# A change to a kernel

A Trainium2 kernel in Tile for eight cores. Each change is traced through the code before it is run; then its result is given, and at the end why.

## The inputs

From the reference program:

~~~python
D_MODEL = 2048
BATCH = 1
SEQ = 256
DEPTH = 2
CHUNK = 64
N_MIXERS = 2
N_LAYERS_A = (DEPTH + 1) // 2
N_LAYERS_B = DEPTH // 2
HEAD_DIM = 64
N_Q_HEADS = D_MODEL // HEAD_DIM
N_KV_HEADS = max(4, N_Q_HEADS // 8)
GQA_GROUP = N_Q_HEADS // N_KV_HEADS
WINDOW = 128
WIN_CHUNKS = WINDOW // CHUNK
QKV_WIDTH = (N_Q_HEADS + 2 * N_KV_HEADS) * HEAD_DIM
SGU_CHUNK = 128
SGU_WIDTH = D_MODEL
SGU_GROUPS = 16
SGU_GROUP_DIM = SGU_WIDTH // SGU_GROUPS
D_FF = -(-8 * D_MODEL // (3 * 256)) * 256
N_MOD = 6
EPS = 1e-6
NEG_INF = -1e30
kernel_name = "hybrid_swa_sink_gmlp_adaln_trunk"
_drawn_inputs = setup_float32
def setup_float32(seed: int = 0) -> dict:
    key = jax.random.key(0)
    ks = jax.random.split(key, 20)
    f32 = jnp.float32
    D = D_MODEL
    T = SGU_CHUNK
    nrm = lambda k, shape, s: jax.random.normal(k, shape, f32) * s
    return {
        "x": nrm(ks[0], (BATCH, SEQ, D), 1.0),
        "c": nrm(ks[1], (BATCH, D), 1.0),
        "w_ada": nrm(ks[2], (DEPTH, D, N_MOD * D), 0.5 * D ** -0.5),
        "b_ada": nrm(ks[3], (DEPTH, N_MOD * D), 0.02),
        "attn_w_qkv": nrm(ks[4], (N_LAYERS_A, D, QKV_WIDTH), D ** -0.5),
        "attn_q_gain": 1.0 + nrm(ks[5], (N_LAYERS_A, HEAD_DIM), 0.05),
        "attn_k_gain": 1.0 + nrm(ks[6], (N_LAYERS_A, HEAD_DIM), 0.05),
        "attn_sinks": nrm(ks[7], (N_LAYERS_A, N_Q_HEADS), 0.5),
        "attn_w_o": nrm(ks[8], (N_LAYERS_A, N_Q_HEADS * HEAD_DIM, D), (N_Q_HEADS * HEAD_DIM) ** -0.5),
        "sgu_w_in": nrm(ks[9], (N_LAYERS_B, D, 2 * SGU_WIDTH), D ** -0.5),
        "sgu_v_gain": 1.0 + nrm(ks[10], (N_LAYERS_B, SGU_WIDTH), 0.05),
        "sgu_w_s": nrm(ks[11], (N_LAYERS_B, SGU_GROUPS, T, T), T ** -0.5),
        "sgu_b_s": 1.0 + nrm(ks[12], (N_LAYERS_B, SGU_GROUPS, T), 0.05),
        "sgu_w_out": nrm(ks[13], (N_LAYERS_B, SGU_WIDTH, D), SGU_WIDTH ** -0.5),
        "ffn_w_gate": nrm(ks[14], (DEPTH, D, D_FF), D ** -0.5),
        "ffn_w_up": nrm(ks[15], (DEPTH, D, D_FF), D ** -0.5),
        "ffn_w_down": nrm(ks[16], (DEPTH, D_FF, D), D_FF ** -0.5),
    }
def setup_float32(seed=0):
    import zlib
    import numpy as np
    out = dict(_drawn_inputs(seed))
    spreads = {}
    factors = {'attn_q_gain': 8.0,
     'attn_k_gain': 8.0,
     'attn_sinks': 8.0,
     'sgu_v_gain': 6.197,
     'sgu_b_s': 5.385}
    for name, (base, spread) in spreads.items():
        noise = np.random.default_rng([zlib.crc32(name.encode()), seed]).standard_normal(out[name].shape)
        drawn = base * np.exp(spread * noise) if base else spread * noise
        out[name] = __import__('jax').numpy.asarray(drawn.astype(out[name].dtype))
    for name, factor in factors.items():
        out[name] = (out[name] * factor).astype(out[name].dtype)
    return out
def setup_inputs():
    return {k: jnp.asarray(v).astype(jnp.bfloat16) for k, v in setup_float32(0).items()}
~~~

## The kernel

This version passes the check below. Lines that stand in the diff are not repeated here, as marked.

~~~python
import numpy as np
from concourse import mybir, bass
from concourse.masks import make_identity
R8 = ("core_a", "core_b", "hbm")
G = [list(range(8))]
BF = mybir.dt.bfloat16
F32 = mybir.dt.float32
AF = mybir.ActivationFunctionType
OP = mybir.AluOpType
AX = mybir.AxisListType
EPS = 1e-6
# ... lines 12 to 17 stand in the diff
        "sgu_w_s": (None, R8, None, None),
        "sgu_b_s": (None, R8, None),
        "sgu_w_out": (None, None, R8),
        "ffn_w_gate": (None, None, R8),
        "ffn_w_up": (None, None, R8),
        "ffn_w_down": (None, R8, None),
    }
def _tables():
    p = np.arange(128)
    q = (p % 64)[:, None].astype(np.float64)
    c = np.arange(128)[None, :]
    d1 = np.abs(q + 64 - c)
    d2 = np.where(c < 64, np.abs(q - c), np.abs(q + 64 - (c - 64)))
    dist = np.concatenate([d1, d2], axis=1).astype(np.float32)
    cols = np.arange(16)[None, :]
    head = 4 * (cols // 2) + 2 * (cols % 2) + (p // 64)[:, None]
    slopes = (-(2.0 ** (-8.0 * (head + 1) / 32))).astype(np.float32)
    return dist, slopes
def kernel(tc, ins, outs):
    nc = tc.nc
    out = outs[0]
    x = ins["x"]
    dist_np, slopes_np = _tables()
    dist_d = nc.inline_tensor(dist_np, name="dist_tab")
    slope_d = nc.inline_tensor(slopes_np, name="slope_tab")
    pools = []
    def pool(*a, **k):
        cm = tc.tile_pool(*a, **k)
        p = cm.__enter__()
        pools.append(cm)
        return p
    cst = pool(name="cst", bufs=1)
    act = pool(name="act", bufs=1)
    wk = pool(name="wk", bufs=2)
    wts = pool(name="wts", bufs=1)
    ps = pool(name="ps", bufs=8, space=bass.MemoryType.PSUM)
# ... lines 54 to 59 stand in the diff
        d = nc.sync.dma_start(out=o, in_=i)
        last.append(d)
        K = 3
        if len(last) > K:
            tc.add_manual_dep(
                d.ins, last[-1 - K].ins.name,
                mybir.DependencyInfo(mybir.DependencyClass.Sync, mybir.DependencyReason.DATA),
# ... lines 67 to 119 stand in the diff
    nc.scalar.dma_start(out=dist[:], in_=dist_d[:, :])
# ... lines 121 to 179 stand in the diff
    nc.gpsimd.memset(blk[:], 0.0)
    nc.gpsimd.memset(blk[0:64, 0:64], 1.0 / 64)
    nc.gpsimd.memset(blk[64:128, 64:128], 1.0 / 64)
    onesf = cst.tile([128, 128], F32, name="onesf")
    nc.gpsimd.memset(onesf[:], 1.0)
    mhalf = cst.tile([128, 1], F32, name="mhalf")
    nc.gpsimd.memset(mhalf[:], -0.5)
    epsb = cst.tile([128, 1], F32, name="epsb")
# ... lines 188 to 193 stand in the diff
    nc.vector.tensor_copy(out=cT[:], in_=b0[:, 0:16])
    b1 = bank(BF, "ba_ps")
    nc.tensor.transpose(b1[:, 0:24], ba_rows[:], ident[0:24, 0:24])
    baT = cst.tile([128, 24], F32, name="baT")
    nc.vector.tensor_copy(out=baT[:], in_=b1[:, 0:24])
    mod = {}
    def ada(l, m, dst=None):
        w = wada[l, m]
        acc = bank(name="ada_ps")
        for t in range(2):
            for k in range(16):
                nc.tensor.matmul(acc[:, t:t + 1], lhsT=w[:, k, 128 * t:128 * t + 128], rhs=cT[:, k:k + 1], start=(k == 0), stop=(k == 15))
        if dst is None:
            o = cst.tile([128, 2], F32, name=f"mod{l}{m}")[:]
        else:
            o = dst
        i = 2 * (6 * l + m)
        if m in (1, 4):
            nc.vector.scalar_tensor_tensor(out=o, in0=acc[:, 0:2], scalar=1.0, in1=baT[:, i:i + 2], op0=OP.add, op1=OP.add)
# ... lines 213 to 254 stand in the diff
    nc.vector.tensor_copy(out=sink[:], in_=sink_b[:])
    kb = act.tile([128, 256], BF, name="kb")
    kmid = act.tile([128, 128], BF, name="kmid")
# ... lines 258 to 291 stand in the diff
        keys = {0: kb[:, 0:64], 1: kb[:, 0:128], 2: kmid[:, :], 3: kb[:, 128:256]}
        for t in range(2):
            for nl in range(2):
                n = 2 * h + nl
                i = 2 * t + nl
                kk = keys[n]
                w = kk.shape[1]
                for hh in range(2):
                    pr = slice(64 * hh, 64 * hh + 64)
                    nc.tensor.matmul(sp[pr, 128 * i:128 * i + w], lhsT=q[pr, t, 64 * nl:64 * nl + 64], rhs=kk[pr, :], start=True, stop=True)
        for t in range(2):
            for nl in range(2):
                n = 2 * h + nl
                i = 2 * t + nl
                w = 64 if n == 0 else 128
                d0 = 128 if n in (0, 2) else 0
                if n == 0:
                    nc.gpsimd.memset(sb[:, i, 64:128], NEG)
                nc.vector.scalar_tensor_tensor(out=sb[:, i, 0:w], in0=dist[:, d0:d0 + w], scalar=slope[:, t:t + 1], in1=sp[:, 128 * i:128 * i + w], op0=OP.mult, op1=OP.add)
        mx = wk.tile([128, 4], F32, name="mx")
        nc.vector.reduce_max(out=mx[:], in_=sb[:], axis=AX.X)
        nm = wk.tile([128, 4], F32, name="nm")
        es = wk.tile([128, 4], F32, name="es")
        sm = wk.tile([128, 4], F32, name="sm")
        for t in range(2):
            nc.vector.tensor_scalar(out=nm[:, 2 * t:2 * t + 2], in0=mx[:, 2 * t:2 * t + 2], scalar1=sink[:, t:t + 1], scalar2=-1.0, op0=OP.max, op1=OP.mult)
        p = sb
        for i in range(4):
            nc.scalar.activation(out=p[:, i, :], in_=sb[:, i, :], func=AF.Exp, bias=nm[:, i:i + 1], accum_out=sm[:, i:i + 1])
        for t in range(2):
            nc.scalar.activation(out=es[:, 2 * t:2 * t + 2], in_=nm[:, 2 * t:2 * t + 2], func=AF.Exp, bias=sink[:, t:t + 1])
        nc.vector.tensor_tensor(out=sm[:], in0=sm[:], in1=es[:], op=OP.add)
        rc = wk.tile([128, 4], F32, name="rc")
        nc.vector.reciprocal(out=rc[:], in_=sm[:])
# ... lines 326 to 331 stand in the diff
        pT = wk.tile([128, 4, 128], BF, name="pT", tag="h1k", bufs=4)
        nc.vector.tensor_copy(out=pT[:].rearrange("p i q -> p (i q)"), in_=pt[:, 0:512])
        oa = bank(name="o_ps")
        vals = {0: vb[:, 0, :], 1: vb[:, 0, :], 2: vmid[:, :], 3: vb[:, 1, :]}
        for t in range(2):
            for nl in range(2):
                i = 2 * t + nl
                for hh in range(2):
                    nc.tensor.matmul(oa[64 * hh:64 * hh + 64, 128 * t + 64 * nl:128 * t + 64 * nl + 64], lhsT=vals[2 * h + nl], rhs=pT[:, i, 64 * hh:64 * hh + 64], start=True, stop=True)
        om = wk.tile([128, 256], BF, name="om", tag="om")
        nc.scalar.copy(out=om[:], in_=oa[:, 0:256])
        return om
    def gather(mine, name, n=256):
        g = big8(name)
        with tc.collective(replica_groups=G, shared_outs=[g[:]], sems=1) as cc:
            inc = cc.remote_dma_broadcast_einops(g[:, :, 0:n], mine, remote_sem=cc.sems[0], repeat="R p f -> S p R f")
            cc.wait_inc(cc.sems[0], inc, acquire=[g[:]])
        return g
    shm = {}
    def proj_res(h, w, g, gate):
        acc = bank(name="proj_ps")
        for t in range(2):
            for k in range(16):
                nc.tensor.matmul(acc[:, 128 * t:128 * t + 128], lhsT=w[:, k, 128 * t:128 * t + 128], rhs=g[:, k // 2, 128 * (k % 2):128 * (k % 2) + 128], start=(k == 0), stop=(k == 15))
        for t in range(2):
            nc.vector.scalar_tensor_tensor(out=resT[:, h, t, :], in0=acc[:, 128 * t:128 * t + 128], scalar=gate[:, t:t + 1], in1=resT[:, h, t, :], op0=OP.mult, op1=OP.add)
    def send_x(h, l, m_sh, m_sc):
        mine = wk.tile([128, 2, 130], BF, name="xs")
        for t in range(2):
            nc.scalar.activation(out=mine[:, t, 0:128], in_=resT[:, h, t, :], func=AF.Identity, scale=mod[l, m_sc][:, t:t + 1], bias=0.0)
        nc.gpsimd.tensor_copy(out=mine[:, :, 128], in_=mod[l, m_sh])
        nc.gpsimd.memset(mine[:, :, 129], 0.0)
        sq = wk.tile([128, 2, 128], BF, name="sqx", tag="sqx")
        nc.vector.tensor_tensor(out=sq[:], in0=resT[:, h, :, :], in1=resT[:, h, :, :], op=OP.mult)
        sp = bank(name="ssx_ps")
        for t in range(2):
            nc.tensor.matmul(sp[:, 0:1], lhsT=sq[:, t, :], rhs=ones[:, 0:1], start=(t == 0), stop=(t == 1))
        s0 = wk.tile([128, 1], F32, name="s0")
        nc.vector.tensor_copy(out=s0[:], in_=sp[:, 0:1])
        g = big8("xg")
        sa = act.tile([128, 8], F32, tag="sva", bufs=4, name="sa")
        with tc.collective(replica_groups=G, shared_outs=[g[:], sa[:]], sems=2) as cc:
            i2 = cc.remote_dma_broadcast_einops(sa[:].unsqueeze(2), s0[:], remote_sem=cc.sems[1], repeat="R p f -> S p R f")
# ... lines 375 to 380 stand in the diff
        nc.gpsimd.tensor_tensor(out=rs[:], in0=rs[:], in1=mhalf[:], op=OP.pow)
        dg = wk.tile([128, 128], F32, name="dg")
        nc.vector.tensor_scalar(out=dg[:], in0=ident[:], scalar1=rs[:], scalar2=None, op0=OP.mult)
        tp = bank(name="rs_ps")
# ... lines 385 to 415 stand in the diff
        nc.vector.tensor_tensor(out=t1[:], in0=acc[:, 0:128], in1=rsb[:], op=OP.mult)
# ... lines 417 to 422 stand in the diff
            for j in range(4):
                f = 4 * q + j
                for k in range(6):
                    nc.tensor.matmul(acc[:, 128 * j:128 * j + 128], lhsT=d[:, k, 128 * f:128 * f + 128], rhs=at[:, k, :], start=(k == 0), stop=(k == 5))
# ... lines 427 to 463 stand in the diff
        nc.tensor.transpose(bk[:, 128 * g:128 * g + 128], ws_sb[:, g, :], ident[:])
    nc.vector.tensor_copy(out=wsT[:].rearrange("p g t -> p (g t)"), in_=bk[:, 0:256])
# ... lines 466 to 538 stand in the diff
        for t in range(2):
            nc.tensor.transpose(ft[:, 128 * t:128 * t + 128], fb[:, t, :], ident[:])
        fm = wk.tile([128, 256], BF, name="fm", tag="vs")
# ... lines 542 to 546 stand in the diff
~~~

## The check

Each version is built for the chip and then run in the instruction-level simulator with its race detector on. The run must end, and the outputs must be finite and agree with the reference within bounds. A version can fail by a data race, a semaphore race, a deadlock, NaN or inf, wrong values, a read of memory that it has not written, or a refusal by the build. The simulator fills memory that was never written with NaN and refuses most reads of bytes that still belong to an earlier tile. Tile gives a tile its slot at its first write; tiles of one tag take their slots in the order in which the code first writes them, while other ready work may be reordered; a deadlock over slots is found when the kernel is built.

## Change 1, to the kernel above

~~~diff
--- before.py
+++ after.py
@@ -12,6 +12,7 @@
 NEG = -1e30
 def input_shard_spec():
     return {
+        "x": (None, None, R8),
         "attn_sinks": (None, R8),
         "attn_w_o": (None, None, R8),
         "sgu_v_gain": (None, R8),
@@ -54,6 +55,15 @@
     def bank(dtype=F32, name="bank"):
         n = 512 if dtype == F32 else 1024
         return ps.tile([128, n], dtype, tag="bank", name=name)
+    ctx = tc.manual_schedule(engines={mybir.EngineType.SP, mybir.EngineType.PE, mybir.EngineType.Activation})
+    ctx.__enter__()
+    c_sb = cst.tile([16, 128], BF, name="c_sb")
+    nc.scalar.dma_start(out=c_sb[:], in_=ins["c"][0, :].rearrange("(k p) -> k p", p=128))
+    xo = cst.tile([128, 2, 256], BF, name="xo")
+    nc.sync.dma_start(out=xo[:], in_=x[0, :, :].rearrange("(h p) f -> p h f", p=128))
+    nc.scalar.preload_act_table_set("silu_and_others")
+    ident = cst.tile([128, 128], BF, name="ident")
+    make_identity(nc, ident[:])
     pid = nc.sync.partition_id()
     last = []
     def wdma(o, i):
@@ -67,53 +77,41 @@
                 reason="bounded load backlog",
             )
         return d
-    c_sb = cst.tile([16, 128], BF, name="c_sb")
-    nc.scalar.dma_start(out=c_sb[:], in_=ins["c"][0, :].rearrange("(k p) -> k p", p=128))
-    ident = cst.tile([128, 128], BF, name="ident")
-    make_identity(nc, ident[:])
     def w8(name):
-        return wts.tile([128, 16, 256], BF, tag="w8", bufs=5, name=name)
+        return wts.tile([128, 16, 256], BF, tag="w8", bufs=6, name=name)
     def big(name):
-        return act.tile([128, 16, 130], BF, tag="big", bufs=6, name=name)
+        return act.tile([128, 16, 128], BF, tag="big", bufs=2, name=name)
     def big8(name):
-        return act.tile([128, 8, 260], BF, tag="big", bufs=6, name=name)
+        return act.tile([128, 8, 260], BF, tag="gat", bufs=4, name=name)
+    def load_half(t, c0, n, src, parts=2):
+        kk = 16 // parts
+        for q in range(parts):
+            wdma(t[:, kk * q:kk * q + kk, c0:c0 + n], src[128 * kk * q:128 * kk * (q + 1), :].rearrange("(k p) f -> p k f", p=128))
     wada = {}
     def load_ada(l, m):
         t = w8(f"ada{l}{m}")
-        for hf in range(2):
-            wdma(
-                t[:, 8 * hf:8 * hf + 8, :],
-                ins["w_ada"][l, 1024 * hf:1024 * hf + 1024, bass.ds(pid * 256 + m * 2048, 256)].rearrange("(k p) f -> p k f", p=128),
-            )
+        load_half(t, 0, 256, ins["w_ada"][l, :, bass.ds(pid * 256 + m * 2048, 256)])
         wada[l, m] = t
     ba_rows = cst.tile([24, 128], BF, name="ba_rows")
+    load_ada(0, 1)
     for l in range(2):
         nc.sync.dma_start(
             out=ba_rows[12 * l:12 * l + 12, :],
             in_=ins["b_ada"][l, :].rearrange("(m r f) -> r m f", m=6, r=8)[bass.ds(pid, 1)].rearrange("o m (t p) -> (o m) t p", p=128),
         )
-    load_ada(0, 1)
-    xr = []
-    for h in range(2):
-        t = big(f"xr{h}")[:].rearrange("p a b -> p (a b)")[:, 0:2048]
-        wdma(t, x[0, 128 * h:128 * h + 128, :])
-        xr.append(t)
     load_ada(0, 0)
     wq = w8("wq")
     wkv = w8("wkv")
     wq_src = ins["attn_w_qkv"][0]
-    for hf in range(2):
-        rows = slice(1024 * hf, 1024 * hf + 1024)
-        ks = slice(8 * hf, 8 * hf + 8)
-        wdma(wq[:, ks, :], wq_src[rows, bass.ds(pid * 256, 256)].rearrange("(k p) f -> p k f", p=128))
+    load_half(wq, 0, 256, wq_src[:, bass.ds(pid * 256, 256)])
     kvh = pid // 2
     for cdst, base in ((0, 2048), (64, 2048), (128, 2304)):
-        wdma(wkv[:, :, cdst:cdst + 64], wq_src[:, bass.ds(kvh * 64 + base, 64)].rearrange("(k p) f -> p k f", p=128))
+        load_half(wkv, cdst, 64, wq_src[:, bass.ds(kvh * 64 + base, 64)], 1)
     wo = w8("wo")
-    for hf in range(2):
-        wdma(wo[:, 8 * hf:8 * hf + 8, :], ins["attn_w_o"][0, 1024 * hf:1024 * hf + 1024, :].rearrange("(k p) f -> p k f", p=128))
-    xo = cst.tile([128, 2, 256], BF, name="xo")
-    nc.sync.dma_start(out=xo[:], in_=x[0, :, bass.ds(pid * 256, 256)].rearrange("(h p) f -> p h f", p=128))
+    load_half(wo, 0, 256, ins["attn_w_o"][0, :, :])
+    load_ada(0, 2)
+    load_ada(0, 4)
+    load_ada(0, 3)
     slope = cst.tile([128, 2], F32, name="slope")
     nc.sync.dma_start(out=slope[:], in_=slope_d[:, bass.ds(pid * 2, 2)])
     dist = cst.tile([128, 256], F32, name="dist")
@@ -121,59 +119,57 @@
     sink_b = cst.tile([128, 2], BF, name="sink_b")
     gains_b = cst.tile([128, 2], BF, name="gains_b")
     for hh in range(2):
-        nc.scalar.dma_start(
+        nc.gpsimd.dma_start(
             out=sink_b[64 * hh:64 * hh + 64, :],
             in_=ins["attn_sinks"][0:1, :].rearrange("o (t hh) -> o hh t", hh=2)[:, hh, :].to_broadcast([64, 2]),
         )
-        nc.scalar.dma_start(out=gains_b[64 * hh:64 * hh + 64, 0:1], in_=ins["attn_q_gain"][0, :].rearrange("(d o) -> d o", o=1))
-        nc.scalar.dma_start(out=gains_b[64 * hh:64 * hh + 64, 1:2], in_=ins["attn_k_gain"][0, :].rearrange("(d o) -> d o", o=1))
+        nc.gpsimd.dma_start(out=gains_b[64 * hh:64 * hh + 64, 0:1], in_=ins["attn_q_gain"][0, :].rearrange("(d o) -> d o", o=1))
+        nc.gpsimd.dma_start(out=gains_b[64 * hh:64 * hh + 64, 1:2], in_=ins["attn_k_gain"][0, :].rearrange("(d o) -> d o", o=1))
     vg_b = cst.tile([128, 2], BF, name="vg_b")
-    nc.scalar.dma_start(out=vg_b[:], in_=ins["sgu_v_gain"][0, :].rearrange("(t p) -> p t", p=128))
+    nc.gpsimd.dma_start(out=vg_b[:], in_=ins["sgu_v_gain"][0, :].rearrange("(t p) -> p t", p=128))
     bs_b = cst.tile([128, 2, 128], BF, name="bs_b")
-    nc.scalar.dma_start(out=bs_b[:], in_=ins["sgu_b_s"][0:1, :, :].to_broadcast([128, 2, 128]))
+    nc.gpsimd.dma_start(out=bs_b[:], in_=ins["sgu_b_s"][0:1, :, :].to_broadcast([128, 2, 128]))
     ws_sb = cst.tile([128, 2, 128], BF, name="ws_sb")
-    nc.scalar.dma_start(out=ws_sb[:], in_=ins["sgu_w_s"][0, :, :, :].rearrange("g t s -> t g s"))
-    load_ada(0, 2)
-    load_ada(0, 4)
-    load_ada(0, 3)
-    def load_ffn(l):
-        a = wts.tile([128, 16, 768], BF, tag="ffn", bufs=3, name=f"fa{l}")
-        b = wts.tile([128, 16, 768], BF, tag="ffn", bufs=3, name=f"fb{l}")
-        d = wts.tile([128, 6, 2048], BF, tag="wd", bufs=1, name=f"wd{l}")
-        g_s, u_s, d_s = ins["ffn_w_gate"][l], ins["ffn_w_up"][l], ins["ffn_w_down"][l]
-        def cols(dst, off, src, lo, n, parts):
-            kk = 16 // parts
-            for q in range(parts):
-                wdma(dst[:, kk * q:kk * q + kk, off:off + n],
-                     src[128 * kk * q:128 * kk * (q + 1), lo:lo + n].rearrange("(k p) f -> p k f", p=128))
-        cols(a, 0, g_s, 0, 384, 4)
-        cols(a, 384, u_s, 0, 384, 4)
-        cols(b, 0, g_s, 384, 320, 4)
-        cols(b, 320, u_s, 640, 64, 1)
-        cols(b, 384, u_s, 384, 256, 2)
-        nc.gpsimd.memset(d[0:64, 5, :], 0.0)
+    nc.gpsimd.dma_start(out=ws_sb[:], in_=ins["sgu_w_s"][0, :, :, :].rearrange("g t s -> t g s"))
+    wd = wts.tile([128, 6, 2048], BF, name="wd")
+    nc.gpsimd.memset(wd[0:64, 5, :], 0.0)
+    ats = []
+    for h in range(2):
+        at = act.tile([128, 6, 128], BF, name=f"ffact{h}")
+        nc.gpsimd.memset(at[0:64, 5, :], 0.0)
+        ats.append(at)
+    ffw = {}
+    def load_a(l):
+        a = wts.tile([128, 16, 768], BF, tag="fa", bufs=2, name=f"fa{l}")
+        load_half(a, 0, 384, ins["ffn_w_gate"][l, :, 0:384], 4)
+        load_half(a, 384, 384, ins["ffn_w_up"][l, :, 0:384], 4)
+        ffw[l, 0] = a
+    def load_bd(l):
+        b = wts.tile([128, 16, 640], BF, tag="fb", bufs=1, name=f"fb{l}")
+        load_half(b, 0, 320, ins["ffn_w_gate"][l, :, 384:704], 4)
+        load_half(b, 320, 320, ins["ffn_w_up"][l, :, 384:704], 4)
+        ffw[l, 1] = b
+        d_s = ins["ffn_w_down"][l]
         for k in range(5):
-            wdma(d[:, k, :], d_s[128 * k:128 * k + 128, :])
-        wdma(d[64:128, 5, :], d_s[640:704, :])
-        return a, b, d
-    ffn0 = load_ffn(0)
+            wdma(wd[:, k, :], d_s[128 * k:128 * k + 128, :])
+        wdma(wd[64:128, 5, :], d_s[640:704, :])
+    load_a(0)
+    load_bd(0)
     load_ada(0, 5)
     load_ada(1, 1)
     load_ada(1, 0)
     wsg = {}
     for part, base in ((1, 2048), (0, 0)):
         wsg[part] = w8(f"wsg{part}")
-        for hf in range(2):
-            wdma(wsg[part][:, 8 * hf:8 * hf + 8, :],
-                 ins["sgu_w_in"][0, 1024 * hf:1024 * hf + 1024, bass.ds(pid * 256 + base, 256)].rearrange("(k p) f -> p k f", p=128))
+        load_half(wsg[part], 0, 256, ins["sgu_w_in"][0, :, bass.ds(pid * 256 + base, 256)])
     load_ada(1, 2)
     wout = w8("wout")
-    for hf in range(2):
-        wdma(wout[:, 8 * hf:8 * hf + 8, :], ins["sgu_w_out"][0, 1024 * hf:1024 * hf + 1024, :].rearrange("(k p) f -> p k f", p=128))
+    load_half(wout, 0, 256, ins["sgu_w_out"][0, :, :])
     load_ada(1, 4)
     load_ada(1, 3)
+    load_a(1)
     load_ada(1, 5)
-    ffn1 = load_ffn(1)
+    load_bd(1)
     ones = cst.tile([128, 128], BF, name="ones")
     nc.gpsimd.memset(ones[:], 1.0)
     blk = cst.tile([128, 128], BF, name="blk")
@@ -188,6 +184,7 @@
     nc.gpsimd.memset(epsb[:], EPS)
     c_act = cst.tile([16, 128], BF, name="c_act")
     nc.scalar.activation(out=c_act[:], in_=c_sb[:], func=AF.Silu)
+    nc.scalar.preload_act_table_set("natural_log_exp_and_others")
     b0 = bank(BF, "cT_ps")
     nc.tensor.transpose(b0[:, 0:16], c_act[:], ident[0:16, 0:16])
     cT = cst.tile([128, 16], BF, name="cT")
@@ -213,42 +210,12 @@
         else:
             nc.vector.tensor_tensor(out=o, in0=acc[:, 0:2], in1=baT[:, i:i + 2], op=OP.add)
         mod[l, m] = o
-    mod_mine = cst.tile([128, 4], F32, name="mod_mine")
-    mod_all = cst.tile([128, 8, 4], F32, name="mod_all")
-    ada(0, 1, mod_mine[:, 0:2])
-    ada(0, 0, mod_mine[:, 2:4])
-    with tc.collective(replica_groups=G, shared_outs=[mod_all[:]], sems=1) as cc:
-        inc = cc.remote_dma_broadcast_einops(mod_all[:], mod_mine[:], remote_sem=cc.sems[0], repeat="R p f -> S p R f")
-        cc.wait_inc(cc.sems[0], inc, acquire=[mod_all[:]])
-    xnT = [big(f"xnT{h}") for h in range(2)]
-    h1T = [big(f"h1T{h}") for h in range(2)]
-    for h in range(2):
-        ss = wk.tile([128, 1], F32, name="ss")
-        nc.scalar.activation(out=h1T[h][:].rearrange("p a b -> p (a b)")[:, 0:2048], in_=xr[h], func=AF.Square, accum_out=ss[:])
-        rs = wk.tile([128, 1], F32, name="rs")
-        nc.vector.tensor_scalar(out=rs[:], in0=ss[:], scalar1=1.0 / 2048, scalar2=EPS, op0=OP.mult, op1=OP.add)
-        nc.gpsimd.tensor_tensor(out=rs[:], in0=rs[:], in1=mhalf[:], op=OP.pow)
-        nc.vector.tensor_scalar(out=xr[h], in0=xr[h], scalar1=rs[:], scalar2=None, op0=OP.mult)
-        for g in range(2):
-            bk = bank(BF, "xt_ps")
-            for j in range(8):
-                nc.tensor.transpose(bk[:, 128 * j:128 * j + 128], xr[h][:, 128 * (8 * g + j):128 * (8 * g + j) + 128], ident[:])
-            eng = nc.vector.tensor_copy if g else nc.scalar.copy
-            eng(out=xnT[h][:, 8 * g:8 * g + 8, 0:128], in_=bk[:].rearrange("p (k r) -> p k r", r=128))
     resT = act.tile([128, 2, 2, 128], F32, name="resT")
     bk = bank(BF, "xo_ps")
     for h in range(2):
         for t in range(2):
             nc.tensor.transpose(bk[:, (2 * h + t) * 128:(2 * h + t) * 128 + 128], xo[:, h, 128 * t:128 * t + 128], ident[:])
     nc.vector.tensor_copy(out=resT[:].rearrange("p h t r -> p (h t r)"), in_=bk[:, 0:512])
-    for k in range(16):
-        sc = mod_all[:, k // 2, k % 2:k % 2 + 1]
-        sh = mod_all[:, k // 2, 2 + k % 2:3 + k % 2]
-        for h in range(2):
-            if (k + h) % 2 == 0:
-                nc.vector.tensor_scalar(out=h1T[h][:, k, 0:128], in0=xnT[h][:, k, 0:128], scalar1=sc, scalar2=sh, op0=OP.mult, op1=OP.add)
-            else:
-                nc.scalar.activation(out=h1T[h][:, k, 0:128], in_=xnT[h][:, k, 0:128], func=AF.Identity, scale=sc, bias=sh)
     gk = cst.tile([128, 1], F32, name="gk")
     nc.vector.scalar_tensor_tensor(out=gk[:], in0=gains_b[:, 0:1], scalar=0.125, in1=gains_b[:, 1:2], op0=OP.mult, op1=OP.mult)
     sink = cst.tile([128, 2], F32, name="sink")
@@ -258,34 +225,66 @@
     vb = act.tile([128, 2, 64], BF, name="vb")
     vmid = act.tile([128, 64], BF, name="vmid")
     qn = [None, None]
-    def qkv(h):
+    shq = cst.tile([128, 4], F32, name="shq")
+    shv = cst.tile([128, 64], F32, name="shv")
+    qacc = [None, None]
+    vacc = [None, None]
+    def qkv_mm(h, j):
+        g = xg[h][0]
+        n = 129 if h == 0 else 128
+        if j == 0:
+            qacc[h] = bank(name="qkv_ps")
+        if j < 3:
+            w = wq[:, :, 128 * j:128 * j + 128] if j < 2 else wkv[:, :, 0:128]
+            for k in range(16):
+                nc.tensor.matmul(qacc[h][:, 132 * j:132 * j + n], lhsT=w[:, k, :], rhs=xk(g, k, n), start=(k == 0), stop=(k == 15))
+            return
+        vacc[h] = bank(name="v_ps")
+        for k in range(16):
+            nc.tensor.matmul(vacc[h][:, 0:64], lhsT=xk(g, k, 128), rhs=wkv[:, k, 128:192], start=(k == 0), stop=(k == 15))
+        if h == 0:
+            for k in range(16):
+                nc.tensor.matmul(vacc[h][:, 64:128], lhsT=g[:, k // 2, 130 * (k % 2) + 128:130 * (k % 2) + 129].to_broadcast([128, 128]), rhs=wkv[:, k, 128:192], start=(k == 0), stop=(k == 15))
+    def qk_norm(h):
+        rsb, rsx = xg[h][1], xg[h][2]
         r = slice(128 * h, 128 * h + 128)
-        acc = bank(name="qkv_ps")
+        a3 = qacc[h][:, 0:396].rearrange("p (j c) -> p j c", j=3)
+        if h == 0:
+            nc.vector.tensor_copy(out=shq[:, 0:3], in_=a3[:, :, 128])
+            nc.vector.tensor_tensor(out=shq[:, 3:4], in0=shq[:, 2:3], in1=gk[:], op=OP.mult)
+        tq = wk.tile([128, 3, 128], F32, name="tq")
+        nc.vector.tensor_tensor(out=tq[:], in0=a3[:, :, 0:128], in1=rsb[:].unsqueeze(1).to_broadcast([128, 3, 128]), op=OP.mult)
+        sq = wk.tile([128, 3, 128], BF, name="sq")
         for j in range(3):
-            for k in range(16):
-                nc.tensor.matmul(acc[:, 128 * j:128 * j + 128], lhsT=(wq[:, k, 128 * j:128 * j + 128] if j < 2 else wkv[:, k, 0:128]), rhs=h1T[h][:, k, 0:128], start=(k == 0), stop=(k == 15))
-        va = bank(name="v_ps")
-        for k in range(16):
-            nc.tensor.matmul(va[:, 0:64], lhsT=h1T[h][:, k, 0:128], rhs=wkv[:, k, 128:192], start=(k == 0), stop=(k == 15))
-        sq = wk.tile([128, 384], BF, name="sq")
-        nc.scalar.activation(out=sq[:], in_=acc[:, 0:384], func=AF.Square)
+            nc.scalar.activation(out=sq[:, j, :], in_=tq[:, j, :], func=AF.Square, bias=shq[:, j:j + 1])
+        kg = wk.tile([128, 128], F32, name="kg")
+        nc.vector.tensor_scalar(out=kg[:], in0=tq[:, 2, :], scalar1=gk[:], scalar2=shq[:, 3:4], op0=OP.mult, op1=OP.add)
         sp = bank(name="sqs_ps")
-        nc.tensor.matmul(sp[:, 0:384], lhsT=blk[:], rhs=sq[:], start=True, stop=True)
-        rr = wk.tile([128, 384], F32, name="rr", bufs=1)
-        nc.scalar.activation(out=rr[:], in_=sp[:, 0:384], func=AF.Ln, bias=epsb[:])
-        nc.scalar.activation(out=rr[:], in_=rr[:], func=AF.Exp, scale=-0.5)
+        nc.tensor.matmul(sp[:, 0:384], lhsT=blk[:], rhs=sq[:].rearrange("p j r -> p (j r)"), start=True, stop=True)
+        rr = wk.tile([128, 3, 128], F32, name="rr", bufs=1)
+        rf = rr[:].rearrange("p j r -> p (j r)")
+        nc.scalar.activation(out=rf, in_=sp[:, 0:384], func=AF.Ln, bias=epsb[:])
+        nc.scalar.activation(out=rf, in_=rf, func=AF.Exp, scale=-0.5)
         q = wk.tile([128, 2, 128], BF, name="qn")
-        nc.vector.tensor_tensor(out=q[:].rearrange("p t r -> p (t r)"), in0=acc[:, 0:256], in1=rr[:, 0:256], op=OP.mult)
-        nc.vector.scalar_tensor_tensor(out=kb[:, r], in0=acc[:, 256:384], scalar=gk[:], in1=rr[:, 256:384], op0=OP.mult, op1=OP.mult)
-        nc.scalar.copy(out=vb[:, h, :], in_=va[:, 0:64])
+        for j in range(2):
+            nc.vector.scalar_tensor_tensor(out=q[:, j, :], in0=tq[:, j, :], scalar=shq[:, j:j + 1], in1=rr[:, j, :], op0=OP.add, op1=OP.mult)
+        nc.vector.tensor_tensor(out=kb[:, r], in0=kg[:], in1=rr[:, 2, :], op=OP.mult)
+        qn[h] = q
         if h == 0:
             nc.gpsimd.tensor_copy(out=kmid[:, 64:128], in_=kb[:, 64:128])
+        else:
+            nc.gpsimd.tensor_copy(out=kmid[:, 0:64], in_=kb[:, 128:192])
+    def v_evac(h):
+        rsx = xg[h][2]
+        if h == 0:
+            nc.vector.tensor_copy(out=shv[:], in_=vacc[h][:, 64:128])
+        nc.vector.scalar_tensor_tensor(out=vb[:, h, :], in0=vacc[h][:, 0:64], scalar=rsx[:], in1=shv[:], op0=OP.mult, op1=OP.add)
+        if h == 0:
             nc.gpsimd.tensor_copy(out=vmid[64:128, :], in_=vb[64:128, 0, :])
         else:
-            nc.gpsimd.tensor_copy(out=kmid[:, 0:64], in_=kb[:, 128:192])
             nc.gpsimd.tensor_copy(out=vmid[0:64, :], in_=vb[0:64, 1, :])
-        qn[h] = q
-    def attn(h):
+    pns = [None, None]
+    def attn_s(h):
         q = qn[h]
         sp = bank(name="s_ps")
         sb = wk.tile([128, 4, 128], F32, name="sb")
@@ -326,6 +325,9 @@
         pn = wk.tile([128, 4, 128], BF, name="pn", tag="h1k", bufs=4)
         for i in range(4):
             nc.vector.tensor_scalar(out=pn[:, i, :], in0=p[:, i, :], scalar1=rc[:, i:i + 1], scalar2=None, op0=OP.mult)
+        pns[h] = pn
+    def attn_v(h):
+        pn = pns[h]
         pt = bank(BF, "pt_ps")
         for i in range(4):
             nc.tensor.transpose(pt[:, 128 * i:128 * i + 128], pn[:, i, :], ident[:])
@@ -375,6 +377,8 @@
             i1 = cc.remote_dma_broadcast_einops(g[:], mine[:].rearrange("p t r -> p (t r)"), remote_sem=cc.sems[0], repeat="R p f -> S p R f")
             cc.wait_inc(cc.sems[1], i2, acquire=[sa[:]])
             cc.wait_inc(cc.sems[0], i1, acquire=[g[:]])
+        return g, sa
+    def recv_x(g, sa):
         rs = wk.tile([128, 1], F32, name="rsx")
         nc.vector.reduce_sum(out=rs[:], in_=sa[:], axis=AX.X)
         nc.vector.tensor_scalar(out=rs[:], in0=rs[:], scalar1=1.0 / 2048, scalar2=EPS, op0=OP.mult, op1=OP.add)
@@ -385,31 +389,36 @@
         nc.tensor.matmul(tp[:, 0:128], lhsT=onesf[:], rhs=dg[:], start=True, stop=True)
         rsb = wk.tile([128, 128], F32, name="rsb")
         nc.scalar.copy(out=rsb[:], in_=tp[:, 0:128])
-        return g, rsb
+        return g, rsb, rs
     def xk(g, k, n):
         return g[:, k // 2, 130 * (k % 2):130 * (k % 2) + n]
-    def ffn(h, l, g, rsb, shw, wts3):
-        a, b, d = wts3
+    def silu_pair(h, j, acc, g, rsb, shw):
+        at = ats[h]
+        v = acc[:].rearrange("p (i c) -> p i c", i=2)
+        if h == 0:
+            nc.vector.tensor_copy(out=shw[:, 2 * j:2 * j + 2], in_=v[:, :, 128])
+        t1 = wk.tile([128, 2, 128], F32, name="t1", tag="t1")
+        nc.vector.tensor_tensor(out=t1[:], in0=v[:, :, 0:128], in1=rsb[:].unsqueeze(1).to_broadcast([128, 2, 128]), op=OP.mult)
+        s = wk.tile([128, 128], F32, name="sil", tag="sil", bufs=4)
+        nc.scalar.activation(out=s[:], in_=t1[:, 0, :], func=AF.Silu, bias=shw[:, 2 * j:2 * j + 1])
+        nc.vector.scalar_tensor_tensor(out=at[:, j, :], in0=t1[:, 1, :], scalar=shw[:, 2 * j + 1:2 * j + 2], in1=s[:], op0=OP.add, op1=OP.mult)
+    def ffn_gu(h, l, j, shw):
+        g, rsb = xg[h][0], xg[h][1]
         n = 129 if h == 0 else 128
-        at = act.tile([128, 6, 128], BF, tag="ffact", bufs=2, name="ffact")
-        nc.gpsimd.memset(at[0:64, 5, :], 0.0)
-        pairs = [(a, 0, 384), (a, 128, 512), (a, 256, 640), (b, 0, 384), (b, 128, 512)]
-        for j, (w, og, ou) in enumerate(pairs):
-            acc = bank(name="gu_ps")
-            for i, o in enumerate((og, ou)):
+        acc = bank(name="gu_ps")
+        if j < 5:
+            w = ffw[l, 0] if j < 3 else ffw[l, 1]
+            off = 128 * j if j < 3 else 128 * (j - 3)
+            up = 384 if j < 3 else 320
+            for i, o in enumerate((off, off + up)):
                 for k in range(16):
                     nc.tensor.matmul(acc[:, 256 * i:256 * i + n], lhsT=w[:, k, o:o + 128], rhs=xk(g, k, n), start=(k == 0), stop=(k == 15))
-            v = acc[:].rearrange("p (i c) -> p i c", i=2)
-            if h == 0:
-                nc.vector.tensor_copy(out=shw[:, 2 * j:2 * j + 2], in_=v[:, :, 128])
-            t1 = wk.tile([128, 2, 128], F32, name="t1", tag="t1")
-            nc.vector.tensor_tensor(out=t1[:], in0=v[:, :, 0:128], in1=rsb[:].unsqueeze(1).to_broadcast([128, 2, 128]), op=OP.mult)
-            s = wk.tile([128, 128], F32, name="sil", tag="sil", bufs=4)
-            nc.scalar.activation(out=s[:], in_=t1[:, 0, :], func=AF.Silu, bias=shw[:, 2 * j:2 * j + 1])
-            nc.vector.scalar_tensor_tensor(out=at[:, j, :], in0=t1[:, 1, :], scalar=shw[:, 2 * j + 1:2 * j + 2], in1=s[:], op0=OP.add, op1=OP.mult)
-        acc = bank(name="gu_ps")
+            silu_pair(h, j, acc, g, rsb, shw)
+            return
+        at = ats[h]
+        w = ffw[l, 1][:].rearrange("p k (i c) -> p k i c", i=2)
         for k in range(16):
-            nc.tensor.matmul(acc[:, 0:n], lhsT=b[:, k, 256:384], rhs=xk(g, k, n), start=(k == 0), stop=(k == 15))
+            nc.tensor.matmul(acc[:, 0:n], lhsT=w[:, k, :, 256:320], rhs=xk(g, k, n), start=(k == 0), stop=(k == 15))
         if h == 0:
             nc.vector.tensor_copy(out=shw[:, 10:11], in_=acc[:, 128:129])
         t1 = wk.tile([128, 128], F32, name="t1b", tag="sil", bufs=4)
@@ -417,6 +426,8 @@
         s = wk.tile([128, 128], F32, name="silb", tag="sil", bufs=4)
         nc.scalar.activation(out=s[64:128, :], in_=t1[0:64, :], func=AF.Silu, bias=shw[0:64, 10:11])
         nc.vector.scalar_tensor_tensor(out=at[64:128, 5, :], in0=t1[64:128, :], scalar=shw[64:128, 10:11], in1=s[64:128, :], op0=OP.add, op1=OP.mult)
+    def ffn_down(h):
+        d, at = wd, ats[h]
         dp = big("dp")
         for q in range(4):
             acc = bank(name="dn_ps")
@@ -427,37 +438,124 @@
             eng = nc.vector.tensor_copy if q % 2 else nc.scalar.copy
             eng(out=dp[:, 4 * q:4 * q + 4, 0:128], in_=acc[:].rearrange("p (j r) -> p j r", r=128))
         return dp
-    def reduce_res(h, dp, gate):
+    def send_red(dp):
         rv = big8("rv")
         with tc.collective(replica_groups=G, shared_outs=[rv[:]], sems=1) as cc:
-            inc = cc.remote_dma_broadcast_einops(rv[:, :, 0:256].rearrange("p s (t r) -> p s t r", t=2), dp[:, :, 0:128].rearrange("p (s t) r -> p s t r", s=8), remote_sem=cc.sems[0], rearrange="R p S t f -> S p R t f")
+            inc = cc.remote_dma_broadcast_einops(rv[:, :, 0:256].rearrange("p s (t r) -> p s t r", t=2), dp[:, :, :].rearrange("p (s t) r -> p s t r", s=8), remote_sem=cc.sems[0], rearrange="R p S t f -> S p R t f")
             cc.wait_inc(cc.sems[0], inc, acquire=[rv[:]])
+        return rv
+    def recv_red(h, rv, gate):
         acc = bank(name="red_ps")
         for r in range(8):
             nc.tensor.matmul(acc[:, 0:256], lhsT=ident[:], rhs=rv[:, r, 0:256], start=(r == 0), stop=(r == 7))
         for t in range(2):
             nc.vector.scalar_tensor_tensor(out=resT[:, h, t, :], in0=acc[:, 128 * t:128 * t + 128], scalar=gate[:, t:t + 1], in1=resT[:, h, t, :], op0=OP.mult, op1=OP.add)
-    qkv(0)
-    om0 = attn(0)
-    og0 = gather(om0[:], "og")
-    qkv(1)
-    om1 = attn(1)
-    og1 = gather(om1[:], "og")
+    shz = cst.tile([128, 4], F32, name="shz")
+    zz = [{}, {}]
+    sgv = [None, None]
+    def sgu_z(h, part):
+        g, rsb = xg[h][0], xg[h][1]
+        n = 129 if h == 0 else 128
+        acc = bank(name="z_ps")
+        for t in range(2):
+            for k in range(16):
+                nc.tensor.matmul(acc[:, 256 * t:256 * t + n], lhsT=wsg[part][:, k, 128 * t:128 * t + 128], rhs=xk(g, k, n), start=(k == 0), stop=(k == 15))
+        v = acc[:].rearrange("p (i c) -> p i c", i=2)
+        if h == 0:
+            nc.vector.tensor_copy(out=shz[:, 2 * part:2 * part + 2], in_=v[:, :, 128])
+        t1 = wk.tile([128, 2, 128], F32, name="zt", tag="t1")
+        nc.vector.tensor_tensor(out=t1[:], in0=v[:, :, 0:128], in1=rsb[:].unsqueeze(1).to_broadcast([128, 2, 128]), op=OP.mult)
+        z = wk.tile([128, 2, 128], BF, name=f"z{part}", tag="h1k", bufs=4)
+        for t in range(2):
+            nc.scalar.activation(out=z[:, t, :], in_=t1[:, t, :], func=AF.Gelu, bias=shz[:, 2 * part + t:2 * part + t + 1])
+        zz[h][part] = z
+    def sgu_v(h):
+        z = zz[h][1]
+        sq = wk.tile([128, 2, 128], BF, name="sqv", tag="sqx")
+        nc.vector.tensor_tensor(out=sq[:], in0=z[:], in1=z[:], op=OP.mult)
+        sp = bank(name="ssv_ps")
+        for t in range(2):
+            nc.tensor.matmul(sp[:, 0:1], lhsT=sq[:, t, :], rhs=ones[:, 0:1], start=(t == 0), stop=(t == 1))
+        s0 = wk.tile([128, 1], F32, name="sv0")
+        nc.vector.tensor_copy(out=s0[:], in_=sp[:, 0:1])
+        sva = act.tile([128, 8], F32, tag="sva", bufs=4, name="sva")
+        with tc.collective(replica_groups=G, shared_outs=[sva[:]], sems=1) as cc:
+            inc = cc.remote_dma_broadcast_einops(sva[:].unsqueeze(2), s0[:], remote_sem=cc.sems[0], repeat="R p f -> S p R f")
+            cc.wait_inc(cc.sems[0], inc, acquire=[sva[:]])
+        vt = bank(BF, "vt_ps")
+        for t in range(2):
+            nc.tensor.transpose(vt[:, 128 * t:128 * t + 128], z[:, t, :], ident[:])
+        sgv[h] = (sva, vt)
+    def sgu_mix(h):
+        sva, vt = sgv[h]
+        rv = wk.tile([128, 1], F32, name="rv1")
+        nc.vector.reduce_sum(out=rv[:], in_=sva[:], axis=AX.X)
+        nc.vector.tensor_scalar(out=rv[:], in0=rv[:], scalar1=1.0 / 2048, scalar2=EPS, op0=OP.mult, op1=OP.add)
+        nc.gpsimd.tensor_tensor(out=rv[:], in0=rv[:], in1=mhalf[:], op=OP.pow)
+        vs = wk.tile([128, 256], BF, name="vs", tag="vs")
+        nc.vector.tensor_scalar(out=vs[:], in0=vt[:, 0:256], scalar1=rv[:], scalar2=None, op0=OP.mult)
+        sv = bank(name="sv_ps")
+        ym = wk.tile([128, 256], BF, name="ym", tag="om")
+        for t in range(2):
+            nc.tensor.matmul(sv[:, 128 * t:128 * t + 128], lhsT=vs[:, 128 * t:128 * t + 128], rhs=wsT[:, t, :], start=True, stop=True)
+        for t in range(2):
+            yt = wk.tile([128, 128], F32, name="yt", tag="sil", bufs=4)
+            nc.vector.scalar_tensor_tensor(out=yt[:], in0=sv[:, 128 * t:128 * t + 128], scalar=vg[:, t:t + 1], in1=bs_b[:, t, :], op0=OP.mult, op1=OP.add)
+            nc.vector.tensor_tensor(out=ym[:, 128 * t:128 * t + 128], in0=yt[:], in1=zz[h][0][:, t, :], op=OP.mult)
+        return ym
+    xg = [None, None]
+    dps = [None, None]
+    og = [None, None]
+    def send(h, l, a, b):
+        xg[h] = send_x(h, l, a, b)
+    def recv(h):
+        xg[h] = recv_x(*xg[h])
+    ada(0, 1)
+    ada(0, 0)
+    send(0, 0, 0, 1)
+    send(1, 0, 0, 1)
+    recv(0)
+    for j in range(4):
+        qkv_mm(0, j)
+    recv(1)
+    qkv_mm(1, 0)
+    qk_norm(0)
+    v_evac(0)
+    qkv_mm(1, 1)
+    attn_s(0)
+    qkv_mm(1, 2)
+    qkv_mm(1, 3)
+    qk_norm(1)
+    v_evac(1)
+    og[0] = gather(attn_v(0)[:], "og")
+    attn_s(1)
     ada(0, 2)
     ada(0, 4)
     ada(0, 3)
+    proj_res(0, wo, og[0], mod[0, 2])
+    send(0, 0, 3, 4)
+    og[1] = gather(attn_v(1)[:], "og")
+    nc.scalar.preload_act_table_set("silu_and_others")
+    proj_res(1, wo, og[1], mod[0, 2])
+    send(1, 0, 3, 4)
     shw0 = cst.tile([128, 11], F32, name="shw0")
     shw1 = cst.tile([128, 11], F32, name="shw1")
-    xg = [None, None]
-    for h, og in enumerate((og0, og1)):
-        proj_res(h, wo, og, mod[0, 2])
-        xg[h] = send_x(h, 0, 3, 4)
-    dps = []
-    for h in range(2):
-        dps.append(ffn(h, 0, *xg[h], shw0, ffn0))
+    recv(0)
+    for j in range(6):
+        ffn_gu(0, 0, j, shw0)
+    recv(1)
+    dps[0] = send_red(ffn_down(0))
+    for j in range(3):
+        ffn_gu(1, 0, j, shw0)
     ada(0, 5)
     ada(1, 1)
     ada(1, 0)
+    recv_red(0, dps[0], mod[0, 5])
+    for j in range(3, 6):
+        ffn_gu(1, 0, j, shw0)
+    send(0, 1, 0, 1)
+    nc.scalar.preload_act_table_set("gelu_and_others")
+    dps[1] = send_red(ffn_down(1))
     wsT = cst.tile([128, 2, 128], BF, name="wsT")
     bk = bank(BF, "ws_ps")
     for g in range(2):
@@ -466,73 +564,38 @@
     nc.gpsimd.memset(wsT[64:128, :, 0:64], 0.0)
     vg = cst.tile([128, 2], F32, name="vg")
     nc.vector.tensor_copy(out=vg[:], in_=vg_b[:])
-    for h in range(2):
-        reduce_res(h, dps[h], mod[0, 5])
-        xg[h] = send_x(h, 1, 0, 1)
-    shz = cst.tile([128, 4], F32, name="shz")
-    def sgu(h, g, rsb):
-        n = 129 if h == 0 else 128
-        zz = {}
-        for part in (1, 0):
-            acc = bank(name="z_ps")
-            for t in range(2):
-                for k in range(16):
-                    nc.tensor.matmul(acc[:, 256 * t:256 * t + n], lhsT=wsg[part][:, k, 128 * t:128 * t + 128], rhs=xk(g, k, n), start=(k == 0), stop=(k == 15))
-            v = acc[:].rearrange("p (i c) -> p i c", i=2)
-            if h == 0:
-                nc.vector.tensor_copy(out=shz[:, 2 * part:2 * part + 2], in_=v[:, :, 128])
-            t1 = wk.tile([128, 2, 128], F32, name="zt", tag="t1")
-            nc.vector.tensor_tensor(out=t1[:], in0=v[:, :, 0:128], in1=rsb[:].unsqueeze(1).to_broadcast([128, 2, 128]), op=OP.mult)
-            z = wk.tile([128, 2, 128], BF, name=f"z{part}", tag="h1k", bufs=4)
-            for t in range(2):
-                nc.scalar.activation(out=z[:, t, :], in_=t1[:, t, :], func=AF.Gelu, bias=shz[:, 2 * part + t:2 * part + t + 1])
-            zz[part] = z
-            if part == 1:
-                sq = wk.tile([128, 2, 128], BF, name="sqv", tag="sqx")
-                nc.gpsimd.tensor_tensor(out=sq[:], in0=z[:], in1=z[:], op=OP.mult)
-                sp = bank(name="ssv_ps")
-                for t in range(2):
-                    nc.tensor.matmul(sp[:, 0:1], lhsT=sq[:, t, :], rhs=ones[:, 0:1], start=(t == 0), stop=(t == 1))
-                s0 = wk.tile([128, 1], F32, name="sv0")
-                nc.vector.tensor_copy(out=s0[:], in_=sp[:, 0:1])
-                sva = act.tile([128, 8], F32, tag="sva", bufs=4, name="sva")
-                with tc.collective(replica_groups=G, shared_outs=[sva[:]], sems=1) as cc:
-                    inc = cc.remote_dma_broadcast_einops(sva[:].unsqueeze(2), s0[:], remote_sem=cc.sems[0], repeat="R p f -> S p R f")
-                    cc.wait_inc(cc.sems[0], inc, acquire=[sva[:]])
-                vt = bank(BF, "vt_ps")
-                for t in range(2):
-                    nc.tensor.transpose(vt[:, 128 * t:128 * t + 128], z[:, t, :], ident[:])
-        rv = wk.tile([128, 1], F32, name="rv1")
-        nc.vector.reduce_sum(out=rv[:], in_=sva[:], axis=AX.X)
-        nc.vector.tensor_scalar(out=rv[:], in0=rv[:], scalar1=1.0 / 2048, scalar2=EPS, op0=OP.mult, op1=OP.add)
-        nc.gpsimd.tensor_tensor(out=rv[:], in0=rv[:], in1=mhalf[:], op=OP.pow)
-        vs = wk.tile([128, 256], BF, name="vs", tag="vs")
-        nc.vector.tensor_scalar(out=vs[:], in0=vt[:, 0:256], scalar1=rv[:], scalar2=None, op0=OP.mult)
-        sv = bank(name="sv_ps")
-        ym = wk.tile([128, 256], BF, name="ym", tag="om")
-        for t in range(2):
-            nc.tensor.matmul(sv[:, 128 * t:128 * t + 128], lhsT=vs[:, 128 * t:128 * t + 128], rhs=wsT[:, t, :], start=True, stop=True)
-        for t in range(2):
-            yt = wk.tile([128, 128], F32, name="yt", tag="sil", bufs=4)
-            nc.vector.scalar_tensor_tensor(out=yt[:], in0=sv[:, 128 * t:128 * t + 128], scalar=vg[:, t:t + 1], in1=bs_b[:, t, :], op0=OP.mult, op1=OP.add)
-            nc.vector.tensor_tensor(out=ym[:, 128 * t:128 * t + 128], in0=yt[:], in1=zz[0][:, t, :], op=OP.mult)
-        return ym
-    yg = []
-    for h in range(2):
-        ym = sgu(h, *xg[h])
-        yg.append(gather(ym[:], "yg"))
+    recv(0)
+    sgu_z(0, 1)
+    recv_red(1, dps[1], mod[0, 5])
+    send(1, 1, 0, 1)
+    sgu_z(0, 0)
+    sgu_v(0)
     ada(1, 2)
+    recv(1)
+    sgu_z(1, 1)
+    og[0] = gather(sgu_mix(0)[:], "yg")
+    sgu_z(1, 0)
+    sgu_v(1)
+    nc.scalar.preload_act_table_set("silu_and_others")
     ada(1, 4)
     ada(1, 3)
+    proj_res(0, wout, og[0], mod[1, 2])
+    send(0, 1, 3, 4)
+    og[1] = gather(sgu_mix(1)[:], "yg")
+    proj_res(1, wout, og[1], mod[1, 2])
+    send(1, 1, 3, 4)
+    recv(0)
+    for j in range(6):
+        ffn_gu(0, 1, j, shw1)
+    recv(1)
+    dps[0] = send_red(ffn_down(0))
+    for j in range(3):
+        ffn_gu(1, 1, j, shw1)
     ada(1, 5)
-    for h in range(2):
-        proj_res(h, wout, yg[h], mod[1, 2])
-        xg[h] = send_x(h, 1, 3, 4)
-    dps = []
-    for h in range(2):
-        dps.append(ffn(h, 1, *xg[h], shw1, ffn1))
-    for h in range(2):
-        reduce_res(h, dps[h], mod[1, 5])
+    for j in range(3, 6):
+        ffn_gu(1, 1, j, shw1)
+    def final(h):
+        recv_red(h, dps[h], mod[1, 5])
         fb = wk.tile([128, 2, 128], BF, name="fb", tag="vs")
         nc.scalar.copy(out=fb[:], in_=resT[:, h, :, :])
         ft = bank(BF, "ft_ps")
@@ -542,5 +605,9 @@
         nc.vector.tensor_copy(out=fm[:], in_=ft[:, 0:256])
         fg = gather(fm[:], "fg")
         nc.sync.dma_start(out=out[0, 128 * h:128 * h + 128, :].rearrange("r (c f) -> r c f", c=8), in_=fg[:, :, 0:256])
+    dps[1] = send_red(ffn_down(1))
+    final(0)
+    final(1)
+    ctx.__exit__(None, None, None)
     for cm in reversed(pools):
         cm.__exit__(None, None, None)
~~~

### Trace

1. Hunks in order.
- `"x"` becomes sharded on its last axis. `manual_schedule` is opened for SP, PE and Activation. `c_sb`, `xo` and `ident` move up, and table preloads are added.
- `w8` goes from bufs 5 to 6. `big` goes to bufs 2 with width 128. `big8` gets its own tag `gat`, bufs 4. `load_half` is new.
- Small loads move to the gpsimd queue.
- `load_ffn` is split into `load_a` (tag `fa`, bufs 2) and `load_bd` (tag `fb`, bufs 1). `wd` becomes one tile made once. `ats` becomes two tiles made once.
- The load list ends `load_ada(1, 3)`, `load_a(1)`, `load_ada(1, 5)`, `load_bd(1)`.
- The first layer's full-x norm and its `mod_all` collective go. qkv now uses the `send_x` gather with shift columns.
- attention, ffn and sgu are split into stages, and the driver interleaves the halves.
- `reduce_res` becomes `send_red` plus `recv_red`. The output stage becomes `final`.

2. Input. The x shard is [1, 256, 256] per core. `x[0, :, :].rearrange("(h p) f -> p h f", p=128)` gives [128, 2, 256], which equals `xo`. The removed full-row loads were the only readers needing 2048 columns. Closed.

3. Space, bytes per partition.
- wts: 6*8192 + 2*24576 + 20480 + 24576 = 143360.
- act: big 2*4096, gat 4*4160, resT 2048, kb/kmid/vb/vmid 1152, ffact 2*1536, sva 128, in all 31232.
- cst: about 6880, with 32-byte rounding and twelve mod tiles.
- wk: xs 1088, sqx 1024, s0 and rsx 128, dg and rsb 2048, tq 3072, sq 1536, kg 1024, rr 1536, qn 1024, sb 4096, five [128,4] tiles 320, h1k 4096, om 1024, t1 2048, sil 2048, sv0 and rv1 128, vs 1024, in all 27264.
- The sum is 208736, against about 208 KiB usable. It fits by about 4,100.

4. qkv PSUM. Group j writes columns 132j to 132j+129, at most 264+129 = 393 of 512. The view `[:, 0:396]` split in three has stride 132, and its column 128 is 128, 260, 392, all written when h is 0. For h=1 only 0:128 of each is read, and n is 128. The groups run one after another in the bank, so each start clears bits only after the previous sum is finished. `vacc` does the same with 0:64 and then 64:128.

5. Algebra of the shift. q is (Wx·sc)·rsb plus shq. `Square` with `bias=shq` squares that, `q` adds shq before multiplying by rr, and `kg` = tq·gk + shq[2]·gk. v is scaled per row by `rsx`, plus shv broadcast from the shift column. `shq` and `shv` are written at h=0 before h=1 reads them. Values agree.

6. The 64-wide tail. `b` is now 640 wide: gate 0:320, up 320:640. Viewed as i=2, c=320, slice 256:320 gives gate 64 and up 64, so 128 columns as lhsT. j=3 takes off 0 and 320, j=4 takes 128 and 448. Correct. `at[0:64, 5, :]` is zeroed once and never rewritten, because the tail writes only partitions 64:128.

7. w8 slots. In load order the tiles are ada01, ada00, wq, wkv, wo, ada02, filling six. Then ada04 takes ada01's slot, ada03 takes ada00's, ada05 takes wq's, ada11 takes wkv's, ada10 takes ada02's, wsg1 takes ada04's, wsg0 takes ada03's, ada12 takes wo's, wout takes ada05's, ada14 takes ada11's, ada13 takes ada10's, ada15 takes ada12's. Is each freed before PE needs the newcomer? ada05 needs `qkv_mm(1, 1)`, which precedes `ada(0, 5)`. ada10 needs `ada(0, 2)`, which precedes `ada(1, 0)`. ada12 needs `proj_res(1, wo, ...)`, which precedes `ada(1, 2)`. wout needs `ada(0, 5)`, which precedes `proj_res(0, wout, ...)`. ada15 needs `ada(1, 2)`, the last reader of ada12, which precedes `ada(1, 5)`. Taken alone, the w8 chain has no cycle.

8. fa and fb. fa1 takes the second slot. fb1 needs fb0 released by `ffn_gu(1, 0, 5, shw0)`, and its own first reader is layer 1's `ffn_gu(0, 1, 3, shw1)`. Taken alone, fine.

9. wd. Formerly each layer had its own tile `wd{l}` in tag `wd`, bufs 1, so a layer 0 reader held a different tile from layer 1's load. Now `wd = wts.tile([128, 6, 2048], BF, name="wd")` is made once, and both `load_bd(0)` and `load_bd(1)` do `wdma(wd[:, k, :], d_s[128 * k:128 * k + 128, :])`. Who reads it, and after which write? `ffn_down` does `d, at = wd, ats[h]`, and its first call is `dps[0] = send_red(ffn_down(0))`, far below `load_bd(1)` in the code. Dependencies follow the traced order of accesses to a tile. The traced order on `wd` is memset, layer 0 writes, layer 1 writes, then all four `ffn_down` reads. So the first read depends on layer 1's writes. No read stands between the two sets of writes, so nothing holds layer 1's load back for layer 0's use.

10. Can those layer 1 writes complete before PE reaches layer 0's `ffn_down(0)`? SP is under `manual_schedule`, taken here to keep the code's order. Even apart from that, `wdma` ties each load to the one three earlier with a Sync edge. Ahead of the wd writes stand `load_ada(1, 5)` and the fb1 loads.
- ada15's slot is ada12's, released after `ada(1, 2)`.
- fb1's slot is fb0's, released after `ffn_gu(1, 0, 5, shw0)`.
- Both matmul groups stand after layer 0's `ffn_down(0)` on PE, also in manual order.

11. The cycle. `ffn_down(0)` on PE waits for the wd load of layer 1. That load waits behind fb1. fb1 waits for fb0's release. The release waits for `ffn_gu(1, 0, 3..5)`, which PE runs after `ffn_down(0)`. The ada15 link closes a second cycle: `ada(1, 2)` too runs after `ffn_down(0)` on PE. If the slots did not block, layer 0 would multiply by layer 1's weights and give wrong values, but the slots do block.

12. Remaining places. `gat` slots: the first two x gathers, og0 and the next xg fill four; og1 takes the first xg's slot, whose last reader was `qkv_mm(0, 3)`. `big` holds dp with two slots, and the third dp waits for the first send. The remote sends' issuing queue is not shown, so no claim rests on it. `at` is rewritten by layer 1 after layer 0's `ffn_down` in traced order, so that reuse is ordered, unlike wd.

13. Weighing. The sums, shapes and algebra hold. The one certain fault is the shared `wd` tile with `load_bd(1)` traced before layer 0's reads. Because ada15 and fb1 need slots freed only by later work, it should show as a slot deadlock while the kernel is being built, before any value could be wrong. Forecast: deadlock.

Verdict before the run: it deadlocks (chance of passing: 3 in 100).

### Result

The version was refused by the build.

~~~text
AssertionError: matmul: the stationary operand (lhsT) lowers to [[10240, 128], [320, 2], [1, 64]], which must be a [K, M] pattern with exactly one free dimension (got 3 dims including the partition dim); slice or rearrange lhsT so its free dims merge (the compiler back end: "RHS AP can only have one free dimension")
~~~

## Trying a fix

The message refuses an lhsT of [[10240, 128], [320, 2], [1, 64]]. A row of `b` is 16*640 = 10240 elements, so this is `w[:, k, :, 256:320]` in the tail of `ffn_gu`: two 64-column runs 320 apart, because `load_bd` puts up at 320. They cannot merge into one free dimension. A repair can make gate 640:704 and up 640:704 neighbours. Storing that up tail at 320:384 and the other 256 up columns at 384:640 gives a plain `256:384` slice without extra matmuls; both up offsets become 384. No other printed lhsT has this form. Behind it stands the `wd` cycle of steps 9 to 11: `load_bd(1)` is traced before layer 0's reads. It has to follow layer 0's last `ffn_down`, and there the single tile can stay.

~~~diff
--- before.py
+++ after.py
@@ -148,5 +148,6 @@
         b = wts.tile([128, 16, 640], BF, tag="fb", bufs=1, name=f"fb{l}")
         load_half(b, 0, 320, ins["ffn_w_gate"][l, :, 384:704], 4)
-        load_half(b, 320, 320, ins["ffn_w_up"][l, :, 384:704], 4)
+        load_half(b, 320, 64, ins["ffn_w_up"][l, :, 640:704], 1)
+        load_half(b, 384, 256, ins["ffn_w_up"][l, :, 384:640], 4)
         ffw[l, 1] = b
         d_s = ins["ffn_w_down"][l]
@@ -170,5 +171,4 @@
     load_a(1)
     load_ada(1, 5)
-    load_bd(1)
     ones = cst.tile([128, 128], BF, name="ones")
     nc.gpsimd.memset(ones[:], 1.0)
@@ -410,5 +410,5 @@
             w = ffw[l, 0] if j < 3 else ffw[l, 1]
             off = 128 * j if j < 3 else 128 * (j - 3)
-            up = 384 if j < 3 else 320
+            up = 384
             for i, o in enumerate((off, off + up)):
                 for k in range(16):
@@ -417,7 +417,7 @@
             return
         at = ats[h]
-        w = ffw[l, 1][:].rearrange("p k (i c) -> p k i c", i=2)
+        w = ffw[l, 1]
         for k in range(16):
-            nc.tensor.matmul(acc[:, 0:n], lhsT=w[:, k, :, 256:320], rhs=xk(g, k, n), start=(k == 0), stop=(k == 15))
+            nc.tensor.matmul(acc[:, 0:n], lhsT=w[:, k, 256:384], rhs=xk(g, k, n), start=(k == 0), stop=(k == 15))
         if h == 0:
             nc.vector.tensor_copy(out=shw[:, 10:11], in_=acc[:, 128:129])
@@ -557,4 +557,5 @@
     nc.scalar.preload_act_table_set("gelu_and_others")
     dps[1] = send_red(ffn_down(1))
+    load_bd(1)
     wsT = cst.tile([128, 2, 128], BF, name="wsT")
     bk = bank(BF, "ws_ps")
~~~

The tail weights become one 128-column run; pairs 3 and 4 read 0/384 and 128/512, all inside 640. No tile grows. Layer 1's `wd` writes now follow all layer 0 reads in the trace, and the SP loads keep their order, so the cycle is gone. What remains is whatever the build had not reached: a slot wait among the manually ordered engines, or the space total. Passing is somewhat more likely than not. Chance of passing: 66 in 100.

The patched version passed the check.

The run confirms both edits together, in the simulator and not on a chip. The patch cures the refused operand. It gives up the even split of the up columns: one transfer more per `load_bd`. The `load_bd(1)` move was not tested alone, and it also traces the fb1 loads later, which only `wd` needed. "It has to follow layer 0's last `ffn_down`" holds for one shared tile; a `wd` tile per layer, as before, is another way.

## Why change 1 failed

The rule comes from the message: in a plain matmul (no `perf_mode`), a stationary operand is a [K, M] pattern with exactly one free dimension, so two runs of adjacent columns with a gap of any length between them, which do not merge into one step and count, cannot serve. Before the change the tail's gate and up parts were loaded side by side, and `b[:, k, 256:384]` was one run.

The second fault has its own rule: reads of a tile depend on the writes traced before them. A tile reused for a second layer must have that layer's load traced after the first layer's last read. The per-layer `wd{l}` tiles protected this before.

On a chip. The build refuses this version, so no program exists and nothing reaches a chip.

The trace in hindsight. Step 6 had the refused operand in hand. It wrote "slice 256:320 gives gate 64 and up 64, so 128 columns as lhsT" and closed with "Correct". It counted columns and took a two-run stationary operand for legal. So step 13's "The sums, shapes and algebra hold" is false for this shape, and its "one certain fault" is not the one that the build reported.

Steps 9 to 11 hold on the traced order of `wd`, and the patched version no longer has that order. The deadlock itself was never run: the refusal comes when the matmul is traced, before slots are scheduled, and no version had only the layout mended.

To carry over. When a change repacks weights so that a plain matmul's lhsT is a rearranged slice, write out its [step, count] pairs and check that the free dimensions merge into one; counting its columns is not enough.
